# A change to a kernel

A Trainium2 kernel in raw Bass. Each change is traced through the code before it is run; then its result is given, and at the end why.

## The inputs

From the reference program:

~~~python
D_MODEL = 1024
BATCH = 1
SEQ = 512
DEPTH = 1
DEC_BATCH = 8
DEC_SEQ = 1
PAST_LEN = 4096
PAGE_SIZE = 128
PLE_DIM = 256
A_WIDTH = D_MODEL
A_GROUPS = 8
A_GROUP_DIM = A_WIDTH // A_GROUPS
A_CHUNK = 128
GLA_HEADS = 4
GLA_DK = D_MODEL // 2 // GLA_HEADS
GLA_DV = D_MODEL // GLA_HEADS
GLA_RANK = 16
GLA_TAU = 16.0
GLA_CHUNK = 16
PEER_HEADS = 8
PEER_NKEYS = 128
PEER_N = PEER_NKEYS * PEER_NKEYS
PEER_DKEY = 256
PEER_TOPK = 16
PEER_BLOCK = 128
DEEPNORM_ALPHA = (2.0 * DEPTH) ** 0.25
DEEPNORM_BETA = (8.0 * DEPTH) ** -0.25
LN_EPS = 1e-5
IN_SIZES = (A_WIDTH, A_WIDTH, GLA_HEADS * GLA_DK, GLA_HEADS * GLA_DK, GLA_HEADS * GLA_DV, GLA_HEADS * GLA_DV, GLA_RANK, D_MODEL, D_MODEL)
IN_COLS = sum(IN_SIZES)
kernel_name = 'hybrid_gmlp_gla_peer_decoder_step'
_drawn_inputs = setup_inputs
def setup_inputs(seed: int = 0) -> dict:
    key = jax.random.key(seed)
    ks = jax.random.split(key, 32)
    def nrm(k, shape, scale):
        return jax.random.normal(k, shape, jnp.float32) * scale
    return {
        'x_prompt': nrm(ks[0], (BATCH, SEQ, D_MODEL), 1.0),
        'x_sample': nrm(ks[1], (DEC_BATCH, DEC_SEQ, D_MODEL), 1.0),
        'state_gla': nrm(ks[2], (DEPTH, DEC_BATCH, GLA_HEADS, GLA_DK, GLA_DV), 0.5),
        'p_prompt': nrm(ks[3], (DEPTH, BATCH, SEQ, PLE_DIM), 1.0),
        'p_sample': nrm(ks[4], (DEPTH, DEC_BATCH, DEC_SEQ, PLE_DIM), 1.0),
        'w_in': nrm(ks[5], (DEPTH, D_MODEL, IN_COLS), D_MODEL ** -0.5),
        'w_s': nrm(ks[6], (DEPTH, A_GROUPS, A_CHUNK, A_CHUNK), A_CHUNK ** -0.5),
        'b_s': 1.0 + nrm(ks[7], (DEPTH, A_GROUPS, A_CHUNK), 0.1),
        'ln_v_g': 1.0 + nrm(ks[8], (DEPTH, A_WIDTH), 0.05),
        'ln_v_b': nrm(ks[9], (DEPTH, A_WIDTH), 0.02),
        'w_gk': nrm(ks[10], (DEPTH, GLA_RANK, GLA_HEADS * GLA_DK), GLA_RANK ** -0.5),
        'b_gk': nrm(ks[11], (DEPTH, GLA_HEADS * GLA_DK), 0.1),
        'gla_norm_g': 1.0 + nrm(ks[12], (DEPTH, GLA_DV), 0.05),
        'w_br_a': nrm(ks[13], (DEPTH, A_WIDTH, D_MODEL), A_WIDTH ** -0.5),
        'w_br_b': nrm(ks[14], (DEPTH, GLA_HEADS * GLA_DV, D_MODEL), (GLA_HEADS * GLA_DV) ** -0.5),
        'w_o': nrm(ks[15], (DEPTH, D_MODEL, D_MODEL), DEEPNORM_BETA * D_MODEL ** -0.5),
        'ln1_g': 1.0 + nrm(ks[16], (DEPTH, D_MODEL), 0.05),
        'ln1_b': nrm(ks[17], (DEPTH, D_MODEL), 0.02),
        'peer_wq': nrm(ks[18], (DEPTH, D_MODEL, PEER_HEADS * PEER_DKEY), D_MODEL ** -0.5),
        'peer_keys': nrm(ks[19], (DEPTH, PEER_HEADS, 2, PEER_NKEYS, PEER_DKEY // 2), (PEER_DKEY // 2) ** -0.5),
        'peer_u': nrm(ks[20], (DEPTH, PEER_N, D_MODEL), D_MODEL ** -0.5),
        'peer_v': nrm(ks[21], (DEPTH, PEER_N, D_MODEL), DEEPNORM_BETA),
        'ln2_g': 1.0 + nrm(ks[22], (DEPTH, D_MODEL), 0.05),
        'ln2_b': nrm(ks[23], (DEPTH, D_MODEL), 0.02),
        'w_pe': nrm(ks[24], (DEPTH, PLE_DIM, D_MODEL), PLE_DIM ** -0.5),
        'w_pg': nrm(ks[25], (DEPTH, D_MODEL, D_MODEL), D_MODEL ** -0.5),
    }
def setup_inputs(seed=0):
    import zlib
    import numpy as np
    out = dict(_drawn_inputs(seed))
    spreads = {}
    factors = {'ln_v_b': 2.857, 'ln2_b': 3.224}
    for name, (base, spread) in spreads.items():
        noise = np.random.default_rng([zlib.crc32(name.encode()), seed]).standard_normal(out[name].shape)
        drawn = base * np.exp(spread * noise) if base else spread * noise
        out[name] = __import__('jax').numpy.asarray(drawn.astype(out[name].dtype))
    for name, factor in factors.items():
        out[name] = (out[name] * factor).astype(out[name].dtype)
    return out
~~~

## The kernel

This version passes the check below. Parts that the changes do not touch are left out, as marked.

~~~python
import math
from contextlib import ExitStack
import concourse.bass as bass
from concourse import mybir
F32 = mybir.dt.float32
U32 = mybir.dt.uint32
ALU = mybir.AluOpType
ACT = mybir.ActivationFunctionType
AX = mybir.AxisListType
D = 1024
T, S = 512, 8
N = T + S
NT = T // 128
HALF = N // 2
KC = D // 128
G = 8
H, DK, DV, RANK = 4, 128, 256, 16
PH, NK, TOPK = 8, 128, 16
SLOTS = PH * TOPK
# ... lines 20 to 23 left out
BLOCKS = ["q0", "k0", "v0", "v1", "va0", "va1", "ua0", "ua1", "r0", "r1",
          "ga0", "ga1", "gb0", "gb1", "bra0", "bra1", "brb0", "brb1"]
RING = 3
ROUTE_PARTS = 7
LEAD = 2
# ... lines 29 to 34 stand in the diff
    return slice(128 * j, 128 * j + rows(j))
def jobs():
    out = [(None, "low", 0)]
    for i, b in enumerate(BLOCKS):
# ... lines 39 to 45 left out
JOBS = jobs()
# ... lines 47 to 50 left out
def decoder_step(nc, x_all, x_t, state, p_t, w_blk, w_gkl, w_gk, b_gk, ws_t, ws0, b_s, lnv_g, lnv_b, gn_g,
                 w_o, ln1_g, ln1_b, w_q, keys_t, u_tab, v_tab, ln2_g, ln2_b, w_pe, w_pg,
                 y_all, st_p, st_s, cv_p, cv_s):
    with ExitStack() as ctx:
        def sem(name):
            return ctx.enter_context(nc.semaphore(name))
        def tensor(name, shape, dt=F32):
            return ctx.enter_context(nc.sbuf_tensor(name, shape, dt))
        WORDS = 52288
        arena = tensor("arena", [128, WORDS])
        def at(off, *shape):
            n = math.prod(shape)
            assert off + n <= WORDS, (off, n)
            v = arena[:, off:off + n]
            if len(shape) == 2:
                v = v.rearrange("p (a b) -> p a b", a=shape[0])
            if len(shape) == 3:
                v = v.rearrange("p (a b c) -> p a b c", a=shape[0], b=shape[1])
            return v
        BW, TW = KC * 512, KC * N
        O_ACT = RING * BW
        O_V = O_ACT + 4 * TW
        O_TMP = O_V + 2 * (NT + 1) * D
# ... lines 74 to 90 left out
        oN = at(place[0] - 2 * H * 128, H, DV)
# ... lines 92 to 94 left out
        bsrow = thin[0:1, 0:G * 128]
        kpad = take(S, 128)
        dg = kpad[0:S, 0, 0:G * S].rearrange("p (a b) -> p a b", a=G)
        bs0 = kpad[0:1, 1, 0:G * S].rearrange("p (a b) -> p a b", a=G)
# ... lines 99 to 105 stand in the diff
        o = O_V + TW + (NT + 1) * D
        qN, qT, pT = at(o, 2, NK), at(o + 256, 2, 128), at(o + 512, 2, 128)
        assert o + 768 <= O_TMP
        ubuf = [at(O_TMP + D * i, D) for i in range(UB)]
# ... lines 110 to 116 stand in the diff
        cand = take(TOPK * TOPK)
        idxf, gatesS = take(SLOTS)[0:S], take(SLOTS)[0:S]
        diag = [take(128) for _ in range(DB)]
        ident = tensor("ident", [128, 128])
        idx = tensor("idx", [128, AHEAD, TOPK], U32)
        gates = tensor("gates", [128, AHEAD, TOPK])
# ... lines 123 to 131 left out
        bn, mv = tensor("bn", [128, 2, 6]), tensor("mv", [128, 2, 2])
        sd, rstd = tensor("sd", [128, 4]), tensor("rstd", [128, 4])
# ... lines 134 to 140 left out
        idxT = tensor("idxT", [SLOTS, S], U32)
        gateT, hS, aS = (tensor(n, [SLOTS, S]) for n in ("gateT", "hS", "aS"))
        wpad = tensor("wpad", [SLOTS, S, S])
        PJ = ctx.enter_context(nc.psum_tensor("PJ", [128, 2, 2, 512], F32))
        X = [ctx.enter_context(nc.psum_tensor(f"X{i}", [128, 1024], F32)) for i in range(2)]
        Y = PJ[:, 0, :, :]
        W = PJ[:, 1, :, :]
        RQ, RT = X[1][:, 0:512], X[1][:, 512:1024]
        xt_in, small_in, row_in, cvx, x_in = (sem(n) for n in ("xt_in", "small_in", "row_in", "cvx", "x_in"))
        blk_in = [sem(f"blk_in{i}") for i in range(RING)]
        const_ok, cst_v = sem("const_ok"), sem("cst_v")
        pj_done, pj_act, pj_dve = sem("pj_done"), sem("pj_act"), sem("pj_dve")
        act_chain, dve_chain, pool_chain = sem("act_chain"), sem("dve_chain"), sem("pool_chain")
        soft_part, log_ok, mid_ok, e_ok, qk_ok = (sem(n) for n in ("soft_part", "log_ok", "mid_ok", "e_ok", "qk_ok"))
        var_ok, sd_ok, vn_ok = sem("var_ok"), sem("sd_ok"), sem("vn_ok")
        z_done, ya_ok = sem("z_done"), sem("ya_ok")
        att_done, att_ok, knat_ok, o_done, kv_done, s_ok = (sem(n) for n in (
            "att_done", "att_ok", "knat_ok", "o_done", "kv_done", "s_ok"))
        ss_ok, orms_ok, on_ok, ot_done, yb_ok = (sem(n) for n in ("ss_ok", "orms_ok", "on_ok", "ot_done", "yb_ok"))
        s0_in = [sem("s0_in0"), sem("s0_in1")]
        kpad_ok, outer_done, s0_new, os_done = (sem(n) for n in ("kpad_ok", "outer_done", "s0_new", "os_done"))
        cv_out, stp_out = sem("cv_out"), sem("stp_out")
        s0_out = [sem("s0_out0"), sem("s0_out1")]
        wo_in, ln1_in, keys_in, wpg_in, wpe_in, ln2_in = (sem(n) for n in (
            "wo_in", "ln1_in", "keys_in", "wpg_in", "wpe_in", "ln2_in"))
        xr_in = [sem(f"xr_in{j}") for j in range(NT + 1)]
        wq_in = [sem(f"wq_in{i}") for i in range(4)]
        pt_in = sem("pt_in")
        w_done, x1_ok, tr_done, x1t_ok = (sem(n) for n in ("w_done", "x1_ok", "tr_done", "x1t_ok"))
        q_done, rq_read, qn_ok, qt_done, qt_ok, s_done, route_ok, exp_in, exp_ok = (sem(n) for n in (
            "q_done", "rq_read", "qn_ok", "qt_done", "qt_ok", "s_done", "route_ok", "exp_in", "exp_ok"))
        u_in = [sem(f"u_in{i}") for i in range(UB)]
        v_in = [sem(f"v_in{i}") for i in range(VB)]
        u_used, h_ok, w_ok, diag_ok, v_used, y_done = (sem(n) for n in (
            "u_used", "h_ok", "w_ok", "diag_ok", "v_used", "y_done"))
# ... lines 176 to 246 stand in the diff
            sp.dma_start(xT, x_t).then_inc(xt_in, 16)
            sp.dma_start(wgk, w_gk).then_inc(small_in, 16)
            sp.dma_start(bgk[:, :], b_gk).then_inc(small_in, 16)
            def load_block(i):
# ... lines 251 to 256 left out
            sp.dma_start(lnvg, lnv_g.partition_broadcast(128)).then_inc(row_in, 16)
            sp.dma_start(lnvb, lnv_b.partition_broadcast(128)).then_inc(row_in, 16)
            sp.dma_start(w00[:, :], ws0.partition_broadcast(S)).then_inc(row_in, 16)
# ... lines 260 to 288 left out
            sp.dma_start(ln1g, ln1_g.partition_broadcast(128)).then_inc(ln1_in, 16)
# ... lines 290 to 294 left out
            sp.wait_ge(pj_dve, len(JOBS) - BEFORE_BRANCH)
            sp.dma_start(ln1b, ln1_b.partition_broadcast(128)).then_inc(ln1_in, 16)
            for j in range(NT + 1):
# ... lines 298 to 314 stand in the diff
        @block.gpsimd
        def _(pool):
            pool.memset(ident[:, :], 0.0).then_inc(pool_chain, 1)
# ... lines 318 to 320 left out
            pool.memset(wpad[:, :, :], 0.0).then_inc(const_ok, 1)
            pool.iota(iotau[:, :], pattern=[[1, TOPK]], base=0, channel_multiplier=0).then_inc(pool_chain, 1)
            pool.wait_ge(pool_chain, 3)
            pool.tensor_copy(iota16[:, :], iotau[:, :]).then_inc(const_ok, 1)
            pool.affine_select(out=ident[:, :], in_=ident[:, :], compare_op=ALU.not_equal, fill=1.0, base=0,
# ... lines 326 to 364 stand in the diff
            def link(ins):
                chain[0] += 1
                ins.then_inc(act_chain, 1)
                act.wait_ge(act_chain, chain[0])
            def deviation(key, p, n, src):
                act.wait_ge(var_ok, SD[key] + 1)
                act.activation(sd[0:p, 0:n], src, ACT.Sqrt).then_inc(sd_ok, 1)
# ... lines 372 to 375 left out
            def evacuate(n):
                blk, kind, part = JOBS[n]
                act.wait_ge(pj_done, n + 1)
                half = PJ[:, n % 2, :, 0:HALF]
                if kind == "low":
                    act.activation(gkl.rearrange("p (a b) -> p a b", a=2), half[0:RANK], ACT.Copy).then_inc(pj_act, 1)
                elif kind == "decay":
                    act.activation(logT[:, part, :].rearrange("p (a b) -> p a b", a=2), half, ACT.Identity,
                                   bias=bgk[:, part:part + 1]).then_inc(pj_act, 1)
                elif kind == "columns":
# ... lines 386 to 388 left out
                    act.activation(t[:, c, :].rearrange("p (a b) -> p a b", a=2), half, func[name[:-1]],
                                   scale=DK ** -0.5 if name[:-1] == "q" else 1.0).then_inc(pj_act, 1)
                else:
# ... lines 392 to 395 left out
                    act.activation(t[0:p, part, c:c + 512], PJ[0:p, n % 2, 0, :], func[name[:-1]]).then_inc(pj_act, 1)
# ... lines 397 to 433 left out
            def gla_norm(j):
# ... lines 435 to 438 left out
                for h in range(H):
                    last = act.activation(oN[0:p, h, :], X[1][0:p, h * DV:(h + 1) * DV], ACT.Square,
                                          accum_out=ss[0:p, h:h + 1])
# ... lines 442 to 444 left out
                for h in range(H):
                    last = act.activation(oN[0:p, h, :], X[1][0:p, h * DV:(h + 1) * DV], ACT.Copy,
                                          scale=rstd[0:p, h:h + 1])
                last.then_inc(on_ok, 1)
            act.wait_ge(qk_ok, NT)
            for j in range(NT):
                act.wait_ge(att_done, j + 1)
                act.activation(knat, X[0][:, 512:1024].rearrange("p (a b) -> p a b", a=H), ACT.Copy).then_inc(knat_ok, 1)
# ... lines 453 to 455 left out
            act.activation(knat[0:S], X[0][0:S, 0:512].rearrange("p (a b) -> p a b", a=H), ACT.Copy).then_inc(knat_ok, 1)
# ... lines 457 to 460 left out
            def route(j, h, part):
# ... lines 462 to 464 left out
                elif part == 1:
                    act.wait_ge(qt_done, r + 1)
                    act.activation(qT[:, :, 0:p], RT[:, 0:256].rearrange("p (a b) -> p a b", a=2)[:, :, 0:p],
                                   ACT.Copy).then_inc(qt_ok, 1)
                elif part == 4:
                    act.wait_ge(exp_in, r + 1)
                    act.activation(ex[0:p, :], top[0:p, :], ACT.Exp, bias=soft[0:p, 0:1],
                                   accum_out=soft[0:p, 1:2]).then_inc(exp_ok, 1)
            def diagonals(n, ks):
                for k in ks:
                    m = n * TOPK + k
# ... lines 476 to 492 stand in the diff
                    route(*args)
                elif what == "sums":
                    diagonals(args[0], range(args[1], args[2]))
                elif what == "weights":
# ... lines 497 to 515 stand in the diff
            def link(ins):
                chain[0] += 1
                ins.then_inc(dve_chain, 1)
                v.wait_ge(dve_chain, chain[0])
            def row_stats(src, p):
                v.bn_stats(bn[0:p, 0, :], src[:, 0:512])
                link(v.bn_stats(bn[0:p, 1, :], src[:, 512:1024]))
                link(v.bn_aggr(mv[0:p, 0, :], bn[0:p].rearrange("p a b -> p (a b)")))
                v.tensor_scalar(mv[0:p, 0, 1:2], mv[0:p, 0, 1:2], EPS, None, ALU.add).then_inc(var_ok, 1)
            def inverse(key, p, n):
                v.wait_ge(sd_ok, SD[key] + 1)
                return v.reciprocal(rstd[0:p, 0:n], sd[0:p, 0:n])
            def layernorm(t, key, g, b, done):
                p = rows(key[1])
                row_stats(t, p)
                link(inverse(key, p, 1))
                link(v.tensor_scalar(t, t, mv[0:p, 0, 0:1], rstd[0:p, 0:1], ALU.subtract, ALU.mult))
                link(v.tensor_tensor(t, t, g[0:p], ALU.mult))
                v.tensor_tensor(t, t, b[0:p], ALU.add).then_inc(done, 1)
# ... lines 535 to 545 left out
            for j in range(NT):
                m = logT[:, :, 128 * j + 63:128 * j + 64].rearrange("p a b -> p (a b)")
                link(v.tensor_scalar(mid[:, j, 0, :], m, -1.0 / TAU, None, ALU.mult))
                v.tensor_scalar(mid[:, j, 1, :], m, 1.0 / TAU, None, ALU.mult).then_inc(mid_ok, 1)
            for j in range(NT):
                m = logT[:, :, 128 * j + 63:128 * j + 64].rearrange("p a b -> p (a b)")
                e = logT[:, :, 128 * j + 127:128 * j + 128].rearrange("p a b -> p (a b)")
                ins = v.tensor_tensor(fac[:, j, :], e, m, ALU.subtract)
# ... lines 554 to 588 left out
            def branch_b(j):
# ... lines 590 to 593 left out
                for q in range(2):
                    dst = rT[:, q::2, cols(j)]
# ... lines 596 to 601 left out
            for j in range(NT):
# ... lines 603 to 610 left out
                src = kv
# ... lines 612 to 645 left out
            for n in range(BEFORE_BRANCH, len(JOBS)):
                blk, _, part = JOBS[n]
# ... lines 648 to 658 left out
            def scaled_add(dst, src):
                p = dst.shape[0]
                chain[0] += 1
                v.scalar_tensor_tensor(out=dst.rearrange("p (a b) -> p a b", a=2),
                                       in0=dst.rearrange("p (a b) -> p a b", a=2), scalar=ALPHA, in1=src[0:p],
                                       op0=ALU.mult, op1=ALU.add).then_inc(dve_chain, 1)
                v.wait_ge(dve_chain, chain[0])
                v.sem_inc(y_read, 1)
# ... lines 667 to 672 left out
            def route(j, h, part):
                p, r = rows(j), ROUTE[j, h]
                if part == 0:
# ... lines 676 to 680 left out
                    v.tensor_scalar(mv[0:p, :, 1:2], mv[0:p, :, 1:2], EPS, None, ALU.add).then_inc(var_ok, 1)
# ... lines 682 to 687 left out
                elif part == 2:
                    v.wait_ge(s_done, r + 1)
                    v.tensor_copy(scores[0:p], RQ[0:p, 256:512].rearrange("p (a b) -> p a b", a=2)).then_inc(rq_read, 1)
# ... lines 691 to 695 left out
                elif part == 4:
# ... lines 697 to 701 left out
                    v.sem_inc(exp_in, 1)
# ... lines 703 to 712 left out
                else:
                    s = slice(h * TOPK, (h + 1) * TOPK)
                    v.wait_ge(exp_ok, r + 1)
                    link(v.reciprocal(soft[0:p, 2:3], soft[0:p, 1:2]))
                    m = (j * PH + h) % AHEAD
                    gate_out, idx_out = (gates[:, m, :], idx[:, m, :]) if j < NT else (gatesS[:, s], idxf[:, s])
                    v.tensor_scalar(gate_out[0:p], ex[0:p, :], soft[0:p, 2:3], None, ALU.mult)
                    link(v.scalar_tensor_tensor(out=idx_out[0:p], in0=e12[0:p, 0, :], scalar=float(NK),
                                                in1=e12[0:p, 1, :], op0=ALU.mult, op1=ALU.add))
# ... lines 722 to 792 stand in the diff
            pe.wait_ge(const_ok, 6)
            pe.wait_ge(small_in, 48)
            pe.wait_ge(xt_in, 16)
            def project(n):
                blk, kind, part = JOBS[n]
# ... lines 798 to 815 left out
                else:
                    src = {"bra": uaT, "brb": rT}.get(BLOCKS[blk][:-1] if blk is not None else "", xT)
# ... lines 818 to 877 left out
            for h in range(H):
# ... lines 879 to 887 left out
                for b in range(S):
                    last = mm(X[1][0:S, h * DV:(h + 1) * DV], qpad[:, b, :], S0[h % 2][:, b, :],
                              start=b == 0, stop=b == S - 1)
                last.then_inc(os_done, 1)
            pe.wait_ge(os_done, H)
            pe.sem_inc(o_done, 1)
            turn_output(NT)
# ... lines 895 to 930 stand in the diff
                last.then_inc(tr_done, 1)
            def queries(j, h):
                p, r = rows(j), ROUTE[j, h]
                pe.wait_ge(x1t_ok, TURN["x1", j] + 1)
# ... lines 935 to 941 stand in the diff
                last.then_inc(q_done, 1)
            def route(j, h, part):
                p, r = rows(j), ROUTE[j, h]
                if part == 1:
                    pe.wait_ge(qn_ok, 2 * r + 2)
                    for i in range(2):
                        last = nc.tensor.transpose(RT[:, i * 128:i * 128 + p], qN[0:p, i, :], ident[0:p, 0:p])
                    last.then_inc(qt_done, 1)
                elif part == 2:
                    pe.wait_ge(qt_ok, r + 1)
                    pe.wait_ge(keys_in, 16)
                    for i in range(2):
                        last = mm(RQ[0:p, 256 + i * 128:384 + i * 128], qT[:, i, 0:p], keysT[:, 2 * h + i, :],
                                  start=True, stop=True)
# ... lines 956 to 993 stand in the diff
                what, args = e[0], e[1:]
                if what in ("wo", "pg", "pe"):
                    wide(*e)
                elif what == "turn":
                    turn(*args)
                elif what == "q":
                    queries(*args)
                elif what == "route":
                    route(*args)
# ... lines 1003 to 1011 stand in the diff
    import numpy as np
    import concourse.bacc as bacc
    from concourse.bass_utils import run_bass_kernel_spmd
    a = {k: np.asarray(t) for k, t in inputs.items()}
# ... lines 1016 to 1022 left out
    for name in BLOCKS:
        kind, i = name[:-1], int(name[-1])
        if kind == "bra":
            src, c = a["w_br_a"][0], 512 * i
        elif kind == "brb":
            src, c = a["w_br_b"][0], 512 * i
        else:
            src, c = w_in, starts[kind] + 512 * i
# ... lines 1031 to 1059 left out
    for name, t in ins.items():
        arrays[f"in_{name}"] = np.ascontiguousarray(t)
        aps.append(nc.dram_tensor(f"in_{name}", t.shape, F32, kind="ExternalInput").ap())
    for name, shape in outs.items():
        aps.append(nc.dram_tensor(f"out_{name}", shape, F32, kind="ExternalOutput").ap())
# ... lines 1065 to 1071 left out
~~~

## The check

Each version is built for the chip and then run in the instruction-level simulator with its race detector on. The run must end, and the outputs must be finite and agree with the reference within bounds. A version can fail by a data race, a semaphore race, a deadlock, NaN or inf, wrong values, a read of memory that it has not written, or a refusal by the build. The simulator fills memory that was never written with NaN and refuses most reads of bytes that still belong to an earlier tile. The race detector takes semaphore waits and drains, with what follows from them, as order. Queue order serves between TensorE's matmuls and transposes, except in the row-tile case below; on another engine it does not order a compute instruction's write after an earlier compute instruction's read, whatever the distance. It also counts as data races, when nothing orders them, two engines on one PSUM bank and 32-partition quadrant, reads included; two matmuls from different row tiles of one tiling mode into one bank and quadrant; and two Pool instructions in which different Q7 cores both read or both write the same 16 partitions, the cores being counted from each operand's start partition. A wait on an engine's compute instruction covers its earlier compute instructions. Most reads of SBUF or PSUM bytes last written under another tensor's name are refused, padding included.

## Change 1, to the kernel above

~~~diff
--- before.py
+++ after.py
@@ -29,6 +29,9 @@
 AHEAD = 4
 UB, VB, DB = 4, 6, 6
 ITERS = NT * PH
+WO_AT = {1: 0, NT: 2, 2: 3, 3: 6}
+FIRST_SAMPLE = 5
+SAMPLE_DOTS_AT, SAMPLE_SUMS_AT = ITERS - 4, ITERS - 3
 def rows(j):
     return 128 if j < NT else S
 def cols(j):
@@ -99,7 +102,7 @@
         qpad = take(S, S)
         wgkl = take(KC, RANK)
         wq = [at(O_ACT + TW * i, KC, 512) for i in range(4)]
-        x1T = [at(2 * BW + D * i, KC, 128) for i in range(2)]
+        x1T, x2T = (at(2 * BW + D * i, KC, 128) for i in range(2))
         keysT = at(2 * BW + 2 * D, 2 * PH, NK)
         ln2g, ln2b, wpe = at(O_V, D), at(O_V + D, D), at(O_V + 2 * D, 2, D)
         x1 = at(O_V + TW, NT + 1, D)
@@ -110,7 +113,7 @@
         vbuf = [at(O_TMP + D * (UB + i), D) for i in range(VB)]
         place[0] = O_TMP + D * (UB + VB)
         sg = take(D)
-        ln1g, ln1b = sg, x1T[1].rearrange("p a b -> p (a b)")
+        ln1g, ln1b = sg, x2T.rearrange("p a b -> p (a b)")
         x1Ts = at(o + 768, KC, S)
         onehot = take(2, TOPK, TOPK)
         scores = onehot.rearrange("p a b c -> p (a b c)")[:, 0:2 * NK].rearrange("p (a b) -> p a b", a=2)
@@ -176,71 +179,106 @@
         y_read, x2_ok, x2t_ok, g_done, g_ok, pe_done, x3_ok = (sem(n) for n in (
             "y_read", "x2_ok", "x2t_ok", "g_done", "g_ok", "pe_done", "x3_ok"))
         it_done, it_ok = sem("it_done"), sem("it_ok")
-        xb_done, hs_ok, wpad_ok = sem("xb_done"), sem("hs_ok"), sem("wpad_ok")
+        xb_done, hs_ok, gs_ok, wpad_ok, ys_done = (sem(n) for n in ("xb_done", "hs_ok", "gs_ok", "wpad_ok", "ys_done"))
         y_out = sem("y_out")
         block = ctx.enter_context(nc.Block())
         def head_at(n):
             return n // PH, n % PH
         def step(n):
-            out = []
-            at_k = {"dots": 0, "sums": 0}
-            def slots(what, count):
-                if n + (what == "dots") in range(ITERS):
-                    out.append((what, n + (what == "dots"), at_k[what], at_k[what] + count))
-                at_k[what] += count
             j, h = head_at(max(n, 0))
             ahead = head_at(n + LEAD) if n + LEAD < ITERS else None
             following = head_at(n + LEAD + 1) if n + LEAD + 1 < ITERS else None
-            samples = (NT, (n - 5) // 3) if n >= 5 and (n - 5) % 3 == 0 and (n - 5) // 3 < PH else None
+            samples = (NT, (n - FIRST_SAMPLE) // 3) if n in range(FIRST_SAMPLE, FIRST_SAMPLE + 3 * PH, 3) else None
+            out = []
+            at_k = {"dots": 0, "sums": 0}
+            def upto(what, k):
+                m = n + (what == "dots")
+                if at_k[what] < k:
+                    if m in range(ITERS):
+                        out.append((what, m, at_k[what], k))
+                    at_k[what] = k
+            parts = []
+            if ahead:
+                parts += [("route", *ahead, part) for part in range(ROUTE_PARTS)]
+            if samples:
+                parts.insert(4, ("q", *samples))
+                parts += [("route", *samples, part) for part in range(ROUTE_PARTS)]
+            if following:
+                parts.insert(12 if samples else 5, ("q", *following))
+            wide = [("wo", j1) for j1, n1 in WO_AT.items() if n1 == n]
+            if h == 2 and j:
+                wide = [("pg", j - 1)]
+            if n == ITERS - 2:
+                wide = [("pg", NT)]
+            for w in wide:
+                for part in range(4):
+                    parts.insert(min(len(parts), 2 + 3 * part), (*w, part))
+            for j1, n1 in WO_AT.items():
+                if n1 == n - 1:
+                    parts += [("x1", j1, part) for part in range(4)]
+            if h == 3 and j or n == ITERS - 1:
+                parts.append(("pe", j - 1 if h == 3 else NT, 3))
+            turn = [("x2", j - 1)] if h == 1 and j else []
+            turn += [("x1", NT)] if n == FIRST_SAMPLE - 1 else []
+            turn += [("x1", j + 1)] if h == 5 and j + 1 < NT else []
+            turn += [("x2", NT)] if n == ITERS - 2 else []
+            for t in turn:
+                parts.insert(4 if t[0] == "x1" else 1, ("turn", *t)) if parts else parts.append(("turn", *t))
+            if n == ITERS - 2:
+                parts = [("turn", "x2", NT)] + [p for p in parts if p[0] != "turn"]
+            if n == SAMPLE_DOTS_AT - 1:
+                out.append(("samples",))
+            if n == SAMPLE_DOTS_AT:
+                out += [("sample dot", b) for b in range(S)]
             if h == 0 and j:
-                out.append(("x2", j - 1))
-            for part, (dots, sums) in enumerate(((2, 2), (3, 1), (1, 1), (1, 1), (1, 1), (1, 1), (0, 0))):
-                if ahead:
-                    out.append(("route", *ahead, part))
-                slots("sums", sums)
-                slots("dots", dots)
-                if part == 2 and samples:
-                    out.append(("q", *samples))
-            if 0 <= n < NT:
-                out.extend([("wo", n + 1), ("x1", n + 1)])
-            if h == 1 and j:
-                out.append(("turn", "x2", j - 1))
-            if h == 2 and j:
-                out.append(("pg", j - 1))
-            if h == 3 and j:
-                out.append(("pe", j - 1))
-            for part, (dots, sums) in enumerate(((1, 1), (1, 1), (1, 1), (1, 1), (1, 1), (0, 0), (0, 0))):
-                if samples:
-                    out.append(("route", *samples, part))
-                slots("sums", sums)
-                slots("dots", dots)
-                if part == 2:
-                    if n == NT:
-                        out.append(("turn", "x1", NT))
-                    if h == 5 and j + 1 < NT:
-                        out.append(("turn", "x1", j + 1))
-                if part == 3 and following:
-                    out.append(("q", *following))
-            slots("sums", TOPK - at_k["sums"])
-            slots("dots", TOPK - at_k["dots"])
+                upto("dots", 3)
+                for part in range(4):
+                    out.append(("x2", j - 1, part))
+                    upto("dots", 4 + part)
+                    upto("sums", part)
+            if n == SAMPLE_SUMS_AT:
+                out.append(("sample sums",))
+                upto("dots", 3)
+                for part in range(4):
+                    out.append(("x2", NT, part))
+                    upto("dots", 4 + part)
+                    upto("sums", 1 + part)
+            d0, s0 = at_k["dots"], at_k["sums"]
+            for i, part in enumerate(parts):
+                out.append(part)
+                f = (i + 1) / (len(parts) + 1)
+                upto("sums", s0 + int((TOPK - s0) * f))
+                upto("dots", min(TOPK, d0 + int((TOPK - d0) * f) + 1))
+            upto("sums", TOPK - 1)
+            upto("dots", TOPK)
+            upto("sums", TOPK)
             if n + 1 < ITERS:
                 out.append(("weights", n + 1))
             return out
-        PLAN = [("wo", 0), ("x1", 0), ("turn", "x1", 0), ("q", 0, 0)]
+        def whole(what, j):
+            return [(what, j, part) for part in range(4)]
+        PLAN = whole("wo", 0) + whole("x1", 0) + [("turn", "x1", 0), ("q", 0, 0)]
         PLAN += [("route", 0, 0, part) for part in range(ROUTE_PARTS)] + [("q", 0, 1)]
         for n in range(-1, ITERS):
             PLAN += step(n)
-        PLAN += [("samples",), ("x2", NT - 1), ("turn", "x2", NT - 1), ("pg", NT - 1), ("pe", NT - 1), ("sample sums",),
-                 ("x2", NT), ("turn", "x2", NT), ("pg", NT), ("pe", NT)]
+        PLAN += whole("x2", NT - 1) + [("turn", "x2", NT - 1)] + whole("pg", NT - 1) + [("pe", NT - 1, 3)]
         def numbers(keys):
             return {k: n for n, k in enumerate(keys)}
-        WIDE = numbers(e for e in PLAN if e[0] in ("wo", "pg", "pe"))
+        WIDE = numbers(e[:2] for e in PLAN if e[0] in ("wo", "pg", "pe") and e[2] == 3)
         TURN = numbers(e[1:] for e in PLAN if e[0] == "turn")
         ROUTE = numbers(e[1:3] for e in PLAN if e[0] == "q")
+        X1 = numbers(e[1] for e in PLAN if e[0] == "x1" and e[2] == 0)
+        X2 = numbers(e[1] for e in PLAN if e[0] == "x2" and e[2] == 0)
         SD = numbers([("va", j) for j in range(NT + 1)] + [("o", j) for j in range(NT + 1)]
-                     + [e if e[0] != "route" else e[:3] for e in PLAN
-                        if e[0] in ("x1", "x2") or (e[0] == "route" and e[3] == 0)])
-        READ = numbers(e for e in PLAN if e[0] in ("x1", "x2"))
+                     + [e[:2] if e[0] != "route" else e[:3] for e in PLAN
+                        if (e[0] in ("x1", "x2") and e[2] == 0) or (e[0] == "route" and e[3] == 0)])
+        READ = numbers(e[:2] for e in PLAN if e[0] in ("x1", "x2") and e[2] == 0)
+        LAST_X1 = list(X1)[-1]
+        def u_number(n, k):
+            return n * TOPK + k + (S if n > SAMPLE_DOTS_AT else 0)
+        def v_number(n, k):
+            return n * TOPK + k + (S if n >= SAMPLE_SUMS_AT else 0)
+        U_SAMPLE, V_SAMPLE = (SAMPLE_DOTS_AT + 1) * TOPK, SAMPLE_SUMS_AT * TOPK
         @block.sync
         def _(sp):
             sp.dma_start(wgkl, w_gkl).then_inc(small_in, 16)
@@ -298,17 +336,18 @@
                 sp.dma_start(x1[0:rows(j), j, :], x_all[cols(j), :]).then_inc(xr_in[j], 16)
             sp.dma_start(keysT, keys_t).then_inc(keys_in, 16)
             sp.dma_start(wq[3], w_q[3]).then_inc(wq_in[3], 16)
-            sp.wait_ge(w_done, WIDE["wo", NT] + 1)
+            sp.wait_ge(w_done, WIDE["wo", LAST_X1] + 1)
+            sp.dma_start(ln2g, ln2_g.partition_broadcast(128)).then_inc(ln2_in, 16)
+            sp.dma_start(ln2b, ln2_b.partition_broadcast(128)).then_inc(ln2_in, 16)
             for i in range(2):
                 sp.dma_start(ring[i], w_pg[i]).then_inc(wpg_in, 16)
             sp.dma_start(wpe, w_pe).then_inc(wpe_in, 16)
-            sp.dma_start(ln2g, ln2_g.partition_broadcast(128)).then_inc(ln2_in, 16)
-            sp.dma_start(ln2b, ln2_b.partition_broadcast(128)).then_inc(ln2_in, 16)
-            for j in range(NT + 1):
-                if j:
-                    sp.wait_ge(w_done, WIDE["pe", j - 1] + 1)
+            order = list(X2)
+            for i, j in enumerate(order):
+                if i:
+                    sp.wait_ge(w_done, WIDE["pe", order[i - 1]] + 1)
                 sp.dma_start(pT[:, :, 0:rows(j)], p_t[:, :, cols(j)]).then_inc(pt_in, 16)
-                sp.wait_ge(x3_ok, j + 1)
+                sp.wait_ge(x3_ok, i + 1)
                 sp.dma_start(y_all[cols(j), :], x1[0:rows(j), j, :]).then_inc(y_out, 16)
             sp.wait_ge(cv_out, 32)
             sp.wait_ge(y_out, 16 * (NT + 1))
@@ -326,39 +365,33 @@
                                pattern=[[-1, 128]], channel_multiplier=1).then_inc(const_ok, 1)
             pool.affine_select(out=mask, in_=mask, compare_op=ALU.is_ge, fill=0.0, base=0,
                                pattern=[[1, 128]], channel_multiplier=-1).then_inc(const_ok, 1)
-            def gather_u(n, k):
-                m = n * TOPK + k
+            def gather_u(m, rows_of):
                 if m >= UB:
                     pool.wait_ge(u_used, m - UB + 1)
-                pool.indirect_dma_start(ubuf[m % UB], None, u_tab, bass.IndirectOffsetOnAxis(
-                    idx[:, n % AHEAD, k:k + 1], 0)).then_inc(u_in[m % UB], 16)
-            def gather_v(n, k):
-                m = n * TOPK + k
+                pool.indirect_dma_start(ubuf[m % UB], None, u_tab, bass.IndirectOffsetOnAxis(rows_of, 0)).then_inc(
+                    u_in[m % UB], 16)
+            def gather_v(m, rows_of):
                 if m >= VB:
                     pool.wait_ge(v_used, m - VB + 1)
-                pool.indirect_dma_start(vbuf[m % VB], None, v_tab, bass.IndirectOffsetOnAxis(
-                    idx[:, n % AHEAD, k:k + 1], 0)).then_inc(v_in[m % VB], 16)
+                pool.indirect_dma_start(vbuf[m % VB], None, v_tab, bass.IndirectOffsetOnAxis(rows_of, 0)).then_inc(
+                    v_in[m % VB], 16)
             pool.wait_ge(route_ok, 1)
             for k in range(TOPK):
-                gather_u(0, k)
+                gather_u(u_number(0, k), idx[:, 0, k:k + 1])
             for n in range(ITERS):
                 if n + 1 < ITERS:
                     pool.wait_ge(route_ok, ROUTE[(n + 1) // PH, (n + 1) % PH] + 1)
+                if n == SAMPLE_DOTS_AT:
+                    pool.wait_ge(it_ok, 2)
+                    for b in range(S):
+                        gather_u(U_SAMPLE + b, idxT[:, b:b + 1])
+                if n == SAMPLE_SUMS_AT:
+                    for b in range(S):
+                        gather_v(V_SAMPLE + b, idxT[:, b:b + 1])
                 for k in range(TOPK):
                     if n + 1 < ITERS:
-                        gather_u(n + 1, k)
-                    gather_v(n, k)
-            pool.wait_ge(it_ok, 2)
-            for b in range(S):
-                m = ITERS * TOPK + b
-                pool.wait_ge(u_used, m - UB + 1)
-                pool.indirect_dma_start(ubuf[m % UB], None, u_tab, bass.IndirectOffsetOnAxis(
-                    idxT[:, b:b + 1], 0)).then_inc(u_in[m % UB], 16)
-            for b in range(S):
-                m = ITERS * TOPK + b
-                pool.wait_ge(v_used, m - VB + 1)
-                pool.indirect_dma_start(vbuf[m % VB], None, v_tab, bass.IndirectOffsetOnAxis(
-                    idxT[:, b:b + 1], 0)).then_inc(v_in[m % VB], 16)
+                        gather_u(u_number(n + 1, k), idx[:, (n + 1) % AHEAD, k:k + 1])
+                    gather_v(v_number(n, k), idx[:, n % AHEAD, k:k + 1])
         @block.scalar
         def _(act):
             chain = [0]
@@ -476,17 +509,18 @@
                     if k == 0:
                         act.wait_ge(w_ok, n + 1)
                     if m >= DB:
-                        act.wait_ge(v_used, m - DB + 1)
+                        act.wait_ge(v_used, v_number(*divmod(m - DB, TOPK)) + 1)
                     act.activation(diag[m % DB], ident[:, :], ACT.Copy, scale=wgt[:, n % 3, k:k + 1]).then_inc(diag_ok, 1)
             for e in PLAN:
                 what, args = e[0], e[1:]
                 if what in ("x1", "x2"):
-                    deviation(e, rows(args[0]), 1, mv[0:rows(args[0]), 0, 1:2])
+                    if args[1] == 0:
+                        deviation(e[:2], rows(args[0]), 1, mv[0:rows(args[0]), 0, 1:2])
                 elif what == "turn":
                     name, j = args
                     p = rows(j)
                     act.wait_ge(tr_done, TURN[args] + 1)
-                    dst = x1Ts if args == ("x1", NT) else x1T[j % 2][:, :, 0:p]
+                    dst = x1Ts if args == ("x1", NT) else (x1T if name == "x1" else x2T)[:, :, 0:p]
                     act.activation(dst, X[0][:, :].rearrange("p (a b) -> p a b", a=KC)[:, :, 0:p], ACT.Copy).then_inc(
                         x1t_ok, 1)
                 elif what == "route":
@@ -497,19 +531,19 @@
                     n = args[0]
                     act.wait_ge(h_ok, n + 1)
                     act.activation(hact[:, n % 2, :], hraw[:, n % 2, :], ACT.Gelu_apprx_tanh).then_inc(g_ok, 1)
-                elif what == "pg":
+                elif what == "pg" and args[1] == 3:
                     j = args[0]
                     p = rows(j)
-                    act.wait_ge(w_done, WIDE[e] + 1)
-                    if j:
-                        act.wait_ge(x3_ok, j)
+                    act.wait_ge(w_done, WIDE[e[:2]] + 1)
+                    if X2[j]:
+                        act.wait_ge(x3_ok, X2[j])
                     act.activation(sg[0:p, :].rearrange("p (a b) -> p a b", a=2), W[0:p], ACT.Sigmoid).then_inc(g_done, 1)
                 elif what == "samples":
                     act.wait_ge(it_done, 2)
-                    act.activation(gateT[:, :], RT[:, 0:8], ACT.Copy).then_inc(it_ok, 1)
-                elif what == "sample sums":
+                    act.activation(gateT[:, :], X[0][:, 512:512 + S], ACT.Copy).then_inc(it_ok, 1)
+                elif what == "sample dot" and args[0] == S - 1:
                     act.wait_ge(hs_ok, 1)
-                    act.activation(aS[:, :], hS[:, :], ACT.Gelu_apprx_tanh).then_inc(g_ok, 1)
+                    act.activation(aS[:, :], hS[:, :], ACT.Gelu_apprx_tanh).then_inc(gs_ok, 1)
         @block.vector
         def _(v):
             chain = [0]
@@ -722,71 +756,88 @@
                     v.sem_inc(route_ok, 1)
             def dots(n, ks):
                 for k in ks:
-                    m = n * TOPK + k
+                    m = u_number(n, k)
                     v.wait_ge(u_in[m % UB], 16 * (m // UB + 1))
                     t = ubuf[m % UB]
                     last = v.tensor_tensor_reduce(out=t, in0=t, in1=x1[:, n // PH, :], scale=1.0, scalar=0.0,
                                                   op0=ALU.mult, op1=ALU.add, accum_out=hraw[:, n % 2, k:k + 1])
                     last.then_inc(u_used, 1)
                 if TOPK - 1 in ks:
-                    v.wait_ge(u_used, (n + 1) * TOPK)
+                    v.wait_ge(u_used, u_number(n, TOPK - 1) + 1)
                     v.sem_inc(h_ok, 1)
             def weights(n):
+                if n >= 3:
+                    v.wait_ge(diag_ok, (n - 2) * TOPK)
                 v.wait_ge(g_ok, n + 1)
                 v.tensor_tensor(wgt[:, n % 3, :], hact[:, n % 2, :], gates[:, n % AHEAD, :], ALU.mult).then_inc(
                     w_ok, 1)
-            def sample_dots():
-                for b in range(S):
-                    m = ITERS * TOPK + b
-                    v.wait_ge(u_in[m % UB], 16 * (m // UB + 1))
-                    v.wait_ge(xb_done, b + 1)
-                    t = ubuf[m % UB].rearrange("p (a b) -> p a b", a=2)
-                    v.tensor_tensor_reduce(out=t, in0=t, in1=X[0][:, :].rearrange("p (a b) -> p a b", a=2), scale=1.0,
-                                           scalar=0.0, op0=ALU.mult, op1=ALU.add,
-                                           accum_out=hS[:, b:b + 1]).then_inc(u_used, 1)
-                v.wait_ge(u_used, ITERS * TOPK + S)
-                v.sem_inc(hs_ok, 1)
-                v.wait_ge(g_ok, ITERS + 1)
+            def sample_dot(b):
+                m = U_SAMPLE + b
+                v.wait_ge(u_in[m % UB], 16 * (m // UB + 1))
+                v.wait_ge(xb_done, b + 1)
+                t = ubuf[m % UB].rearrange("p (a b) -> p a b", a=2)
+                v.tensor_tensor_reduce(out=t, in0=t, in1=X[0][:, :].rearrange("p (a b) -> p a b", a=2), scale=1.0,
+                                       scalar=0.0, op0=ALU.mult, op1=ALU.add,
+                                       accum_out=hS[:, b:b + 1]).then_inc(u_used, 1)
+                if b == S - 1:
+                    v.wait_ge(u_used, U_SAMPLE + S)
+                    v.sem_inc(hs_ok, 1)
+            def sample_weights():
+                v.wait_ge(gs_ok, 1)
                 v.wait_ge(it_ok, 2)
                 v.tensor_tensor(wpad[:, :, :].rearrange("p a b -> p (a b)")[:, 0:S * S:S + 1], aS[:, :], gateT[:, :],
                                 ALU.mult).then_inc(wpad_ok, 1)
-            for e in PLAN:
-                what, args = e[0], e[1:]
-                if what in ("x1", "x2"):
-                    j = args[0]
-                    t = x1[0:rows(j), j, :]
+            def residual_norm(what, j, part):
+                p = rows(j)
+                t = x1[0:p, j, :]
+                g, b, done = (ln1g, ln1b, x1_ok) if what == "x1" else (ln2g, ln2b, x2_ok)
+                if part == 0:
                     if what == "x1":
                         v.wait_ge(ln1_in, 32)
                         v.wait_ge(xr_in[j], 16)
                         v.wait_ge(w_done, WIDE["wo", j] + 1)
                         scaled_add(t, W)
-                        layernorm(t, e, ln1g, ln1b, x1_ok)
                     else:
                         v.wait_ge(ln2_in, 32)
-                        v.wait_ge(y_done, j + 1)
-                        scaled_add(t, Y)
-                        layernorm(t, e, ln2g, ln2b, x2_ok)
+                        if j < NT:
+                            v.wait_ge(y_done, j + 1)
+                            scaled_add(t, Y)
+                        else:
+                            v.wait_ge(ys_done, 1)
+                            scaled_add(t, W)
+                    row_stats(t, p)
+                elif part == 1:
+                    link(inverse((what, j), p, 1))
+                    link(v.tensor_scalar(t, t, mv[0:p, 0, 0:1], rstd[0:p, 0:1], ALU.subtract, ALU.mult))
+                elif part == 2:
+                    link(v.tensor_tensor(t, t, g[0:p], ALU.mult))
+                else:
+                    v.tensor_tensor(t, t, b[0:p], ALU.add).then_inc(done, 1)
+            for e in PLAN:
+                what, args = e[0], e[1:]
+                if what in ("x1", "x2"):
+                    residual_norm(*e)
                 elif what == "route":
                     route(*args)
                 elif what == "dots":
                     dots(args[0], range(args[1], args[2]))
                 elif what == "weights":
-                    if args[0] >= 3:
-                        v.wait_ge(diag_ok, (args[0] - 2) * TOPK)
                     weights(args[0])
                 elif what == "pe":
                     j = args[0]
                     p = rows(j)
-                    v.wait_ge(g_done, j + 1)
-                    v.wait_ge(w_done, WIDE[e] + 1)
+                    v.wait_ge(g_done, X2[j] + 1)
+                    v.wait_ge(w_done, WIDE[e[:2]] + 1)
                     s2 = sg[0:p, :].rearrange("p (a b) -> p a b", a=2)
                     link(v.tensor_tensor(s2, s2, W[0:p], ALU.mult))
                     v.tensor_tensor(x1[0:p, j, :], x1[0:p, j, :], sg[0:p, :], ALU.add).then_inc(x3_ok, 1)
                 elif what == "samples":
                     v.wait_ge(it_done, 2)
-                    v.tensor_copy(idxT[:, :], RQ[:, 0:8]).then_inc(it_ok, 1)
+                    v.tensor_copy(idxT[:, :], X[0][:, 0:S]).then_inc(it_ok, 1)
+                elif what == "sample dot":
+                    sample_dot(*args)
                 elif what == "sample sums":
-                    sample_dots()
+                    sample_weights()
         @block.tensor
         def _(pe):
             mm = nc.tensor.matmul
@@ -895,36 +946,46 @@
             pe.wait_ge(yb_ok, NT + 1)
             for n in range(BEFORE_GATES, len(JOBS)):
                 project(n)
-            def wide(what, j):
+            def wide(what, j, part):
                 p = rows(j)
                 if what == "wo":
-                    if j:
-                        pe.wait_ge(y_read, READ["x1", j - 1] + 1)
+                    if part == 0 and X1[j]:
+                        pe.wait_ge(y_read, READ["x1", list(X1)[X1[j] - 1]] + 1)
                     lhs = [gaT[:, c, cols(j)] for c in range(KC)]
                     rhs = [[ring[s][:, c, :] for c in range(KC)] for s in range(2)]
                 elif what == "pg":
-                    pe.wait_ge(y_read, READ["x1", NT] + 1)
-                    if j:
-                        pe.wait_ge(x3_ok, j)
-                    pe.wait_ge(x1t_ok, TURN["x2", j] + 1)
-                    pe.wait_ge(wpg_in, 32)
-                    lhs = [x1T[j % 2][:, c, 0:p] for c in range(KC)]
+                    if part == 0:
+                        pe.wait_ge(y_read, READ["x1", LAST_X1] + 1)
+                        if j == NT:
+                            pe.wait_ge(y_read, READ["x2", NT] + 1)
+                        if X2[j]:
+                            pe.wait_ge(x3_ok, X2[j])
+                        pe.wait_ge(x1t_ok, TURN["x2", j] + 1)
+                        pe.wait_ge(wpg_in, 32)
+                    lhs = [x2T[:, c, 0:p] for c in range(KC)]
                     rhs = [[ring[s][:, c, :] for c in range(KC)] for s in range(2)]
                 else:
-                    pe.wait_ge(g_done, j + 1)
+                    pe.wait_ge(g_done, X2[j] + 1)
                     pe.wait_ge(wpe_in, 16)
-                    pe.wait_ge(pt_in, 16 * (j + 1))
+                    pe.wait_ge(pt_in, 16 * (X2[j] + 1))
                     lhs = [pT[:, c, 0:p] for c in range(2)]
                     rhs = [[wpe[:, c, 512 * s:512 * s + 512] for c in range(2)] for s in range(2)]
-                for c in range(len(lhs)):
+                chunks = range(2) if what == "pe" else range(2 * part, 2 * part + 2)
+                for c in chunks:
                     for s in range(2):
                         last = mm(W[0:p, s, :], lhs[c], rhs[s][c], start=c == 0, stop=c == len(lhs) - 1)
-                last.then_inc(w_done, 1)
+                if part == 3:
+                    last.then_inc(w_done, 1)
             def turn(what, j):
                 p = rows(j)
-                pe.wait_ge(x1_ok if what == "x1" else x2_ok, j + 1)
+                if what == "x1":
+                    pe.wait_ge(x1_ok, X1[j] + 1)
+                else:
+                    pe.wait_ge(x2_ok, X2[j] + 1)
                 if TURN[what, j]:
                     pe.wait_ge(x1t_ok, TURN[what, j])
+                if (what, j) == ("x2", NT):
+                    pe.wait_ge(u_used, U_SAMPLE + S)
                 for c in range(KC):
                     last = nc.tensor.transpose(X[0][:, c * 128:c * 128 + p], x1[0:p, j, c * 128:(c + 1) * 128],
                                                ident[0:p, 0:p])
@@ -935,7 +996,7 @@
                 if r:
                     pe.wait_ge(rq_read, r)
                 pe.wait_ge(wq_in[h // 2], 16)
-                src = x1T[j % 2] if j < NT else x1Ts
+                src = x1T if j < NT else x1Ts
                 for c in range(KC):
                     last = mm(RQ[0:p, 0:256], src[:, c, 0:p], wq[h // 2][:, c, (h % 2) * 256:(h % 2 + 1) * 256],
                               start=c == 0, stop=c == KC - 1)
@@ -956,38 +1017,39 @@
                     last.then_inc(s_done, 1)
             def sums(n, ks):
                 for k in ks:
-                    m = n * TOPK + k
-                    first, final = m % SLOTS == 0, m % SLOTS == SLOTS - 1
+                    m, d = v_number(n, k), n * TOPK + k
+                    first, final = d % SLOTS == 0, d % SLOTS == SLOTS - 1
                     if first and n:
                         pe.wait_ge(y_read, READ["x2", n // PH - 1] + 1)
                     pe.wait_ge(v_in[m % VB], 16 * (m // VB + 1))
-                    pe.wait_ge(diag_ok, m + 1)
+                    pe.wait_ge(diag_ok, d + 1)
                     for s in range(2):
-                        last = mm(Y[:, s, :], diag[m % DB], vbuf[m % VB][:, 512 * s:512 * s + 512], start=first, stop=final)
+                        last = mm(Y[:, s, :], diag[d % DB], vbuf[m % VB][:, 512 * s:512 * s + 512], start=first, stop=final)
                     last.then_inc(v_used, 1)
                     if final:
                         pe.wait_ge(v_used, m + 1)
                         pe.sem_inc(y_done, 1)
+            def sample_row(b):
+                if b == 0:
+                    pe.wait_ge(it_ok, 2)
+                else:
+                    pe.wait_ge(u_used, U_SAMPLE + b)
+                for s in range(2):
+                    last = mm(X[0][:, 512 * s:512 * s + 512], ident[0:S, b:b + 1].broadcast_to([S, 128]),
+                              x1[0:S, NT, 512 * s:512 * s + 512], start=True, stop=True)
+                last.then_inc(xb_done, 1)
             def sample_sums():
-                pe.wait_ge(x1t_ok, TURN["x2", NT - 1] + 1)
+                pe.wait_ge(wpad_ok, 1)
+                pe.wait_ge(x3_ok, NT - 1)
                 for b in range(S):
-                    if b:
-                        pe.wait_ge(u_used, ITERS * TOPK + b)
-                    for s in range(2):
-                        last = mm(X[0][:, 512 * s:512 * s + 512], ident[0:S, b:b + 1].broadcast_to([S, 128]),
-                                  x1[0:S, NT, 512 * s:512 * s + 512], start=True, stop=True)
-                    last.then_inc(xb_done, 1)
-                pe.wait_ge(wpad_ok, 1)
-                pe.wait_ge(y_read, READ["x2", NT - 1] + 1)
-                for b in range(S):
-                    m = ITERS * TOPK + b
+                    m = V_SAMPLE + b
                     pe.wait_ge(v_in[m % VB], 16 * (m // VB + 1))
                     for s in range(2):
-                        last = mm(Y[0:S, s, :], wpad[:, b, :], vbuf[m % VB][:, 512 * s:512 * s + 512],
+                        last = mm(W[0:S, s, :], wpad[:, b, :], vbuf[m % VB][:, 512 * s:512 * s + 512],
                                   start=b == 0, stop=b == S - 1)
                     last.then_inc(v_used, 1)
-                pe.wait_ge(v_used, ITERS * TOPK + S)
-                pe.sem_inc(y_done, 1)
+                pe.wait_ge(v_used, V_SAMPLE + S)
+                pe.sem_inc(ys_done, 1)
             pe.wait_ge(pj_dve, len(JOBS) - BEFORE_BRANCH)
             pe.wait_ge(wo_in, 32)
             for e in PLAN:
@@ -1003,9 +1065,12 @@
                 elif what == "sums":
                     sums(args[0], range(args[1], args[2]))
                 elif what == "samples":
-                    pe.wait_ge(route_ok, len(ROUTE))
-                    nc.tensor.transpose(RQ[:, 0:8], idxf, ident[0:S, 0:S]).then_inc(it_done, 1)
-                    nc.tensor.transpose(RT[:, 0:8], gatesS, ident[0:S, 0:S]).then_inc(it_done, 1)
+                    pe.wait_ge(route_ok, ROUTE[NT, PH - 1] + 1)
+                    pe.wait_ge(x1t_ok, TURN["x2", NT - 2] + 1)
+                    nc.tensor.transpose(X[0][:, 0:S], idxf, ident[0:S, 0:S]).then_inc(it_done, 1)
+                    nc.tensor.transpose(X[0][:, 512:512 + S], gatesS, ident[0:S, 0:S]).then_inc(it_done, 1)
+                elif what == "sample dot":
+                    sample_row(*args)
                 elif what == "sample sums":
                     sample_sums()
 def kernel(**inputs):
~~~

### Trace

1. Hunks in order.
 - Constants `WO_AT = {1: 0, NT: 2, 2: 3, 3: 6}`, `FIRST_SAMPLE = 5`, `SAMPLE_DOTS_AT, SAMPLE_SUMS_AT` = 28, 29.
 - `x1T` becomes one buffer, and `x2T` is the second; `ln1b` aliases `x2T`.
 - New semaphores `gs_ok`, `ys_done`.
 - `step(n)` is rebuilt from a `parts` list; wo, pg, x1 and x2 are cut into four parts. New numberings `X1`, `X2`, `LAST_X1`, `u_number`, `v_number`.
 - SP: ln2 loads move ahead of the w_pg and w_pe loads; stores follow `X2`.
 - Pool: sample gathers move into iterations 28 and 29.
 - ACT: diagonal wait, turn destinations, pg part 3, `gateT` from X[0], `gs_ok`.
 - DVE: `sample_dot`, `sample_weights`, `residual_norm` in parts, moved `diag_ok` wait.
 - PE: `wide` by part, `turn` waits, `sums` with two numbers, `sample_row`, sample sums into W, id transposes into X[0].

2. Buffer halves. `x1T` and `x2T` sit at 2*BW and 2*BW + D, 1024 words each, the same places as the two old buffers. `ln1b` is read by x1 steps. The last x1 is j = 3 at n = 7 (`n1 == n - 1` with n1 = 6), and the first x2 turn is n = 9. PE's turn waits on `x2_ok`, which DVE raises after x1 3, and ACT waits on `tr_done` before writing. This aliasing is ordered.

3. Does one `x1T` lose rows still needed? The turn of x1 1 is at n = 5 (h == 5). The last query of token block 0, (0, 7), is `following` at n = 4. PE issues it before the transposes, and ACT writes after `tr_done`, which covers earlier PE instructions. The order holds.

4. Order of the x1 blocks. PLAN starts with wo 0 and x1 0. Then the wo/x1 pairs fall as follows: wo 1 at n = 0 and x1 1 at n = 1; wo NT at n = 2 and x1 NT at n = 3; wo 2 at n = 3 and x1 2 at n = 4; wo 3 at n = 6 and x1 3 at n = 7. So `X1` = {0: 0, 1: 1, 4: 2, 2: 3, 3: 4}. READ for these is also 0, 1, 2, 3, 4, since the first x2 comes at n = 8.

5. Step n = 3 shares two kinds of W work, so its list is run by hand. `ahead` = head 5 = (0, 5), giving r0..r6. `samples` is None, as 3 < 5. `following` = (0, 6) goes in at index 5: r0 r1 r2 r3 r4 q r5 r6. `wide` = the four parts of wo 2, inserted at 2, 5, 8, 11: r0 r1 wo0 r2 r3 wo1 r4 q wo2 r5 r6 wo3. Only then does `parts += [("x1", j1, part) ...]` with n1 = 2 append the four parts of x1 NT. Thus wo 2 comes before x1 NT in PLAN.

6. What does PE need at wo 2, part 0? The line is `if part == 0 and X1[j]: pe.wait_ge(y_read, READ["x1", list(X1)[X1[j] - 1]] + 1)`. X1[2] = 3 and list(X1)[2] = NT, so it waits for READ["x1", NT] + 1 = 3. The wait protects W, which holds wo NT until `scaled_add(t, W)` has read it.

7. Who raises `y_read` to 3? The printed `v.sem_inc(y_read, 1)` sits inside `scaled_add`, called at part 0 of each x1 or x2. After x1 0 and x1 1 the value is 2. The third increment is x1 NT part 0, at the end of step 3 in DVE's walk of the same PLAN.

8. Can DVE reach that point while PE stands at wo0? DVE must first run `route(0, 5, 2)`, whose first line is `v.wait_ge(s_done, r + 1)`. For (0, 5), r = 5: the queries run (0,0), (0,1), then one per step from n = -1, and no sample query precedes n = 5. It waits for `s_done` 6. PE raises `s_done` in its own `route` part 2, once per head, and the sixth is the r2 entry, directly behind wo0 apart from dots and sums. PE is in `pe.wait_ge(y_read, 3)` and cannot issue it.

9. Is there another path to `s_done` 6? Heads 0 to 4 give five increments: heads 0 and 1 before n = 0, and heads 2, 3, 4 at n = 0, 1, 2. The needed sixth belongs to head 5. ACT and SP do not raise `y_read` in any printed line. The cycle closes: PE needs DVE's x1 NT, DVE needs PE's head-5 scores.

10. The other wide steps. At n = 0, wo 1 waits for y_read 1 from x1 0, done before. At n = 2, wo NT waits for 2, from x1 1 at n = 1. At n = 6, wo 3 waits for 4, from x1 2 at n = 4. Only n = 3 puts the write ahead of the read it waits for.

11. Later places. `x3_ok` 3 before sample sums is met by pe 2 at n = 27. The n = 29 x2 NT reads W after `ys_done`. The pg at n = 30 waits for that read. Step 29 numbers the V gathers with +8 on both sides, and the U numbers get +8 from n = 29 in both Pool and DVE. These close, but the run would not come so far.

12. SP before n = 3: its ln2 loads wait for `w_done` of wo 3, after the stall. The wait at part 0 is present, so W is not overwritten early and no race on W precedes the stall. No new operand up to step 3 is of an illegal kind: wo writes W from the same operands, and each bank's start and stop fall at chunks 0 and 7 across the four parts.

13. Weighing: the cycle of steps 6 to 9 follows from program order alone, so it holds on every schedule and for any data. The forecast is a deadlock in iteration 3, with PE on `y_read` >= 3 and DVE on `s_done` >= 6.

Verdict before the run: it deadlocks (chance of passing: 3 in 100).

### Result

The version deadlocked.

~~~text
DeadlockException: Deadlock detected!
simulate(): machine quiescent with 39 timeline(s) still parked — deadlock:
  core 0 I-12581: parked on SemWait { wait: SyncWait { sync_type: semaphore, id: 192, ant_name: Some("y_read"), wait_mode: sem_ge_imm, wait_value: Some(3), wait_reg: None }, receive_overhead_ns: 29 }
  core 0 I-141: parked on SemWait { wait: SyncWait { sync_type: semaphore, id: 163, ant_name: Some("w_done"), wait_mode: sem_ge_imm, wait_value: Some(5), wait_reg: None }, receive_overhead_ns: 0 }
  core 0 I-4785: parked on SemWait { wait: SyncWait { sync_type: semaphore, id: 174, ant_name: Some("exp_in"), wait_mode: sem_ge_imm, wait_value: Some(6), wait_reg: None }, receive_overhead_ns: 8 }
[cut]
~~~

## Trying a fix

Steps 5 to 9 found it: the message's `y_read` 3 is PE's wait at wo 2 in iteration 3; `exp_in` 6 is ACT behind head 5. DVE's line is cut. A repair must put wo 2 after x1 NT; `WO_AT` alone sets this.

~~~diff
--- before.py
+++ after.py
@@ -30,5 +30,5 @@
 UB, VB, DB = 4, 6, 6
 ITERS = NT * PH
-WO_AT = {1: 0, NT: 2, 2: 3, 3: 6}
+WO_AT = {1: 0, NT: 2, 2: 4, 3: 6}
 FIRST_SAMPLE = 5
 SAMPLE_DOTS_AT, SAMPLE_SUMS_AT = ITERS - 4, ITERS - 3
~~~

With wo 2 in iteration 4, x1 NT in iteration 3 has already raised `y_read` to 3. Then x1 2 runs in iteration 5, before wo 3 in iteration 6, and its turn comes only at 13. `X1`, `READ` and `WIDE` keep their orders, and no buffer moves. What remains is a second fault hidden by the stall, chiefly in the sample work of iterations 27 to 31, where the traced counts agree. Chance of passing: 83 in 100.

The patched version passed the check.

The pass confirms that the cycle is gone and that the sample work of iterations 27 to 31 completes; it does not test the patched version on a chip. The wait on W stays, so the patch cures the fault. It gives up wo 2 and x1 2 at their planned iterations, each one later. "`WO_AT` alone sets this" is false: the places at which the `parts.insert` and `parts +=` lines put the entries also do, and are another place to mend. "A repair must put wo 2 after x1 NT" is too strict: it is enough that nothing DVE runs before part 0 of x1 NT needs work that PE issues only after its wait at wo 2.

## Why change 1 failed

The rule, from the code, is that in-order streams must not wait in a cycle. The kernel before the change emitted `("wo", n + 1), ("x1", n + 1)` together, so each read of W came before the next wo. The Trainium skill's page "Debugging Trainium Hangs" lists unsatisfiable semaphore waits as a cause, so a chip would hang too (not run).

The trace in hindsight. The trace's forecast was right, and by the real cause. Step 5, the hand-built list for n = 3, decided it, with steps 6 to 9 closing the cycle. The message confirms the waits of PE in step 6 and of SP in step 12; DVE's wait stays unnamed. Step 11's later places were not reached in the failing run, but the patched version keeps those lines and completes.

To carry over. When a shared plan is rebuilt by inserting and appending entries, write out the order of each read that frees a buffer and the next write that waits for it. Check that the read does not lie, on its own engine, behind anything that needs work the waiting engine issues only after its wait.
